# A change to a kernel

A Trainium2 kernel in Tile for eight cores. Each change is traced through the code before it is run; then its result is given, and at the end why.

## The inputs

From the reference program:

~~~python
D_MODEL = 1024
BATCH = 1
SEQ = 4096
DEPTH = 2
N_HEADS = 16
N_KV_HEADS = 4
HEAD_DIM = 64
GROUP = N_HEADS // N_KV_HEADS
ATTN_WIDTH = N_HEADS * HEAD_DIM
KV_WIDTH = N_KV_HEADS * HEAD_DIM
WINDOW = 128
BLOCK = 128
ATTN_IN = 2 * ATTN_WIDTH + 2 * KV_WIDTH
POOL_WIDTH = D_MODEL
POOL_WINDOWS = (2, 4, 8, 16)
N_POOL_GROUPS = len(POOL_WINDOWS)
POOL_GC = POOL_WIDTH // N_POOL_GROUPS
POOL_IN = 2 * POOL_WIDTH
N_MIXERS = 2
N_A = (DEPTH + 1) // 2
N_B = DEPTH // 2
EPS = 1e-6
kernel_name = "hybrid_swa_sink_multiscale_pool"
_drawn_inputs = setup_float32
def setup_float32(seed: int = 0) -> dict:
    key = jax.random.key(0)
    ks = jax.random.split(key, 12)
    out_scale = 1.0 / math.sqrt(2.0 * DEPTH)
    x = jax.random.normal(ks[0], (BATCH, SEQ, D_MODEL), jnp.float32)
    norm_g = 1.0 + 0.05 * jax.random.normal(ks[1], (DEPTH, D_MODEL), jnp.float32)
    attn_w_in = jax.random.normal(ks[2], (N_A, D_MODEL, ATTN_IN), jnp.float32) * D_MODEL ** -0.5
    attn_sinks = 0.5 * jax.random.normal(ks[3], (N_A, N_HEADS), jnp.float32)
    attn_w_out = jax.random.normal(ks[4], (N_A, ATTN_WIDTH, D_MODEL), jnp.float32) * ATTN_WIDTH ** -0.5 * out_scale
    pool_w_in = jax.random.normal(ks[5], (N_B, D_MODEL, POOL_IN), jnp.float32) * D_MODEL ** -0.5
    pool_w_mix = jax.random.normal(ks[6], (N_B, N_POOL_GROUPS, POOL_GC, POOL_GC), jnp.float32) * POOL_GC ** -0.5
    pool_scale = 1.0 + 0.1 * jax.random.normal(ks[7], (N_B, POOL_WIDTH), jnp.float32)
    pool_w_out = jax.random.normal(ks[8], (N_B, POOL_WIDTH, D_MODEL), jnp.float32) * POOL_WIDTH ** -0.5 * out_scale
    final_g = 1.0 + 0.05 * jax.random.normal(ks[9], (D_MODEL,), jnp.float32)
    return {"x": x, "norm_g": norm_g, "attn_w_in": attn_w_in, "attn_sinks": attn_sinks,
            "attn_w_out": attn_w_out, "pool_w_in": pool_w_in, "pool_w_mix": pool_w_mix,
            "pool_scale": pool_scale, "pool_w_out": pool_w_out, "final_g": final_g}
def setup_float32(seed=0):
    import zlib
    import numpy as np
    out = dict(_drawn_inputs(seed))
    spreads = {}
    factors = {'norm_g': 2.839, 'attn_sinks': 31.392}
    for name, (base, spread) in spreads.items():
        noise = np.random.default_rng([zlib.crc32(name.encode()), seed]).standard_normal(out[name].shape)
        drawn = base * np.exp(spread * noise) if base else spread * noise
        out[name] = __import__('jax').numpy.asarray(drawn.astype(out[name].dtype))
    for name, factor in factors.items():
        out[name] = (out[name] * factor).astype(out[name].dtype)
    return out
def setup_inputs():
    return {k: jnp.asarray(v).astype(jnp.bfloat16) for k, v in setup_float32(0).items()}
~~~

## The kernel

This version passes the check below.

~~~python
from contextlib import ExitStack
import ml_dtypes
import numpy as np
import concourse.bass as bass
from concourse import mybir
from concourse.libnrt import get_dma_mask_from_physical, logical_to_physical_core_id
BF = mybir.dt.bfloat16
F32 = mybir.dt.float32
U8 = mybir.dt.uint8
ALU = mybir.AluOpType
ACTF = mybir.ActivationFunctionType
AX = mybir.AxisListType
ENG = mybir.EngineType
EPS = 1e-6
NCORE = 8
TOK = 512
NB = 4
D = 1024
KT = 8
WINDOWS = (2, 4, 8, 16)
HALO = 16
PW = 130
def input_shard_spec():
    return {}
def _tables():
    bf = ml_dtypes.bfloat16
    ident = np.eye(128, dtype=np.float32).astype(bf)
    qi = np.arange(128)[:, None]
    kj = np.arange(128)[None, :]
    upper = (kj > qi).astype(np.uint8)
    neg = np.zeros((NCORE, 128, 128), np.float32)
    neg[0] = -1e28
    ratio = np.ones((NCORE, 4, HALO), np.float32)
    for g, w in enumerate(WINDOWS):
        for t in range(HALO):
            ratio[0, g, t] = w / min(t + 1, w)
    ratio = np.broadcast_to(ratio[:, None], (NCORE, 128, 4, HALO)).reshape(NCORE, 128, 4 * HALO)
    return ident, upper, neg.astype(bf), np.ascontiguousarray(ratio)
def _rank_of(arm):
    return arm.logical % NCORE
def _route(arm, rank):
    dst = logical_to_physical_core_id(arm.logical - arm.logical % NCORE + rank, arm.node_id_4)
    return dict(
        pid=dst % NCORE,
        routing_id=arm.pa.rid,
        dma_engine_mask=get_dma_mask_from_physical(arm.pa.phys, dst),
    )
def _arrivals_at_root():
    phys = [logical_to_physical_core_id(r, 0) for r in range(NCORE)]
    return sum(bin(get_dma_mask_from_physical(phys[r], phys[0])).count("1") for r in range(1, NCORE))
def kernel(tc, ins, outs):
    nc = tc.nc
    out = outs[0]
    ident_np, upper_np, neg_np, ratio_np = _tables()
    ident_d = nc.inline_tensor(ident_np, name="c_ident")
    upper_d = nc.inline_tensor(upper_np, name="c_upper")
    neg_d = nc.inline_tensor(neg_np, name="c_neg")
    ratio_d = nc.inline_tensor(ratio_np, name="c_ratio")
    pid = nc.sync.partition_id()
    x_blk = ins["x"].rearrange("o (n p) d -> n p (o d)", p=128)
    w_in = ins["attn_w_in"].rearrange("o (k p) n -> p (o k) n", p=128)
    w_out = ins["attn_w_out"].rearrange("o (k p) n -> p (o k) n", p=128)
    p_in = ins["pool_w_in"].rearrange("o (k p) n -> p (o k) n", p=128)
    p_mix = ins["pool_w_mix"].rearrange("o g (c p) d -> p (o g) c d", p=128)
    p_out = ins["pool_w_out"].rearrange("o (k p) n -> p (o k) n", p=128)
    out_v = out.rearrange("o (r b p) d -> p b r (o d)", r=NCORE, b=NB)
    top = ExitStack()
    wp = top.enter_context(tc.sbuf_pool(name="persist", bufs=1))
    ident = wp.tile([128, 128], BF, name="ident")
    upper = wp.tile([128, 128], U8, name="upper")
    neg = wp.tile([128, 128], BF, name="neg")
    ones = wp.tile([128, 128], BF, name="ones")
    ratio = wp.tile([128, 4, HALO], F32, name="ratio")
    gb = wp.tile([128, 3, D], BF, name="gb")
    sink_b = wp.tile([128, 16], BF, name="sink_b")
    sink_f = wp.tile([128, 4, 2, 2], F32, name="sink_f")
    scl_b = wp.tile([128, KT], BF, name="scl_b")
    scl = wp.tile([128, KT], F32, name="scl")
    nz = wp.tile([128, 1], F32, name="nz")
    nhalf = wp.tile([128, 1], F32, name="nhalf")
    x1 = wp.tile([128, NB, D], F32, name="x1")
    wpin = wp.tile([128, KT, 2 * D], BF, name="wpin")
    wmix = wp.tile([128, 4, 2, 256], BF, name="wmix")
    stat = top.enter_context(tc.sbuf_pool(name="stat", bufs=4))
    junkp = top.enter_context(tc.sbuf_pool(name="junk", bufs=2))
    hp = top.enter_context(tc.sbuf_pool(name="hp", bufs=2))
    psA = top.enter_context(tc.psum_pool(name="psA", bufs=2))
    psT = top.enter_context(tc.psum_pool(name="psT", bufs=2))
    def rstd_of(src):
        ss = stat.tile([128, 1], F32, name="ss")
        junk = junkp.tile([128, D], BF, name="junk")
        nc.scalar.activation(junk[:], src, ACTF.Square, accum_out=ss[:])
        ms = stat.tile([128, 1], F32, name="ms")
        nc.vector.tensor_scalar(ms[:], ss[:], 1.0 / D, EPS, ALU.mult, ALU.add)
        rs = stat.tile([128, 1], F32, name="rs")
        nc.gpsimd.tensor_tensor(rs[:], ms[:], nhalf[:], ALU.pow)
        return rs
    nc.gpsimd.memset(nhalf[:], -0.5)
    nc.gpsimd.memset(ones[:], 1.0)
    sched = tc.manual_schedule(engines={ENG.PE})
    sched.__enter__()
    l1 = ExitStack()
    ap = l1.enter_context(tc.sbuf_pool(name="l1", bufs=1))
    ahp = l1.enter_context(tc.sbuf_pool(name="l1h", bufs=2))
    x = ap.tile([128, NB + 1, D], BF, name="x")
    wo = ap.tile([128, KT, D], BF, name="wo")
    QT = ap.tile([128, KT, TOK], BF, name="QT")
    KTt = ap.tile([128, 4, TOK + 128], BF, name="KTt")
    V = ap.tile([128, NB + 1, 256], BF, name="V")
    gate = ap.tile([128, KT, TOK], BF, name="gate")
    GT = ap.tile([128, KT, TOK], BF, name="GT")
    l1w = ExitStack()
    app = l1w.enter_context(tc.sbuf_pool(name="l1w", bufs=1, side="right"))
    hT = app.tile([128, KT, TOK + 128], BF, name="hT")
    wi = app.tile([128, KT, 2560], BF, name="wi")
    nc.scalar.dma_start(out=ident[:], in_=ident_d[:, :])
    nc.scalar.dma_start(out=gb[:, 0], in_=ins["norm_g"][0:1, :].broadcast_to([128, D]))
    for p in range(NB + 1):
        src = pid * NB + (3 - p) if p < 4 else (pid * NB + 31) % 32
        nc.sync.dma_start(out=x[:, p], in_=x_blk[bass.ds(src, 1)].rearrange("n p d -> p (n d)"))
    nc.scalar.dma_start(out=wi[:, :, 1280:1536], in_=w_in[:, :, 1280:1536])
    nc.scalar.dma_start(out=wi[:, :, 1024:1280], in_=w_in[:, :, 1024:1280])
    nc.sync.dma_start(out=wi[:, :, 0:512], in_=w_in[:, :, 0:512])
    nc.sync.dma_start(out=wi[:, :, 512:1024], in_=w_in[:, :, 512:1024])
    nc.sync.dma_start(out=sink_b[:], in_=ins["attn_sinks"][0:1, :].broadcast_to([128, 16]))
    nc.sync.dma_start(out=upper[:], in_=upper_d[:, :])
    nc.sync.dma_start(out=neg[:], in_=neg_d[bass.ds(pid, 1)].rearrange("n p d -> p (n d)"))
    nc.sync.dma_start(out=wi[:, :, 1536:2048], in_=w_in[:, :, 1536:2048])
    nc.sync.dma_start(out=wi[:, :, 2048:2560], in_=w_in[:, :, 2048:2560])
    nc.sync.dma_start(out=wo[:], in_=w_out)
    nc.sync.dma_start(out=gb[:, 1], in_=ins["norm_g"][1:2, :].broadcast_to([128, D]))
    nc.sync.dma_start(out=wpin[:, :, 0:D], in_=p_in[:, :, 0:D])
    nc.sync.dma_start(out=wpin[:, :, D:], in_=p_in[:, :, D:])
    nc.sync.dma_start(out=wmix[:], in_=p_mix)
    nc.sync.dma_start(out=ratio[:].rearrange("p a b -> p (a b)"), in_=ratio_d[bass.ds(pid, 1)].rearrange("n p d -> p (n d)"))
    nc.sync.dma_start(out=scl_b[:], in_=ins["pool_scale"].rearrange("o (k p) -> p (o k)", p=128))
    nc.sync.dma_start(out=gb[:, 2], in_=ins["final_g"].rearrange("(o d) -> o d", o=1).broadcast_to([128, D]))
    nc.vector.tensor_copy(sink_f[:].rearrange("p kv s j -> p kv j s"), sink_b[:].rearrange("p (kv j s) -> p kv j s", kv=4, j=2))
    nc.vector.tensor_scalar(scl[:], scl_b[:], 0.5, None, ALU.mult)
    nc.vector.tensor_scalar(nz[:], neg[:, 0:1], 0.0, None, ALU.is_equal)
    def normed_T(src, g, dst, evac):
        rs = rstd_of(src)
        h = hp.tile([128, D], BF, name="h")
        nc.vector.scalar_tensor_tensor(h[:], src, rs[:], g, ALU.mult, ALU.mult)
        def transposes():
            tr = psT.tile([128, KT, 128], BF, name="tr")
            for k in range(KT):
                nc.tensor.transpose(tr[:, k], h[:, k * 128:(k + 1) * 128], ident[:])
            evac(dst, tr[:])
        return transposes
    def acc_tile():
        return psA.tile([128, 512], F32, name="acc")
    def vproj(p):
        acc = acc_tile()
        for k in range(KT):
            nc.tensor.matmul(acc[:, :256], lhsT=hT[:, k, p * 128:(p + 1) * 128], rhs=wi[:, k, 1280:1536], start=k == 0, stop=k == KT - 1)
        nc.vector.tensor_copy(V[:, p], acc[:, :256])
    def kproj(i, lo, n):
        acc = acc_tile()
        for k in range(KT):
            nc.tensor.matmul(acc[:, :n], lhsT=wi[:, k, 1024 + i * 128:1024 + (i + 1) * 128], rhs=hT[:, k, lo:lo + n], start=k == 0, stop=k == KT - 1)
        for s in range(2):
            r = slice(s * 64, (s + 1) * 64)
            nc.scalar.copy(KTt[0:64, 2 * i + s, lo:lo + n], acc[r, :n])
            nc.vector.tensor_copy(KTt[64:128, 2 * i + s, lo:lo + n], acc[r, :n])
    def qproj(t):
        acc = acc_tile()
        for k in range(KT):
            nc.tensor.matmul(acc[:], lhsT=wi[:, k, t * 128:(t + 1) * 128], rhs=hT[:, k, 0:TOK], start=k == 0, stop=k == KT - 1)
        nc.scalar.mul(QT[:, t], acc[:], 0.125)
    def zproj(t):
        acc = acc_tile()
        for k in range(KT):
            nc.tensor.matmul(acc[:], lhsT=wi[:, k, 1536 + t * 128:1536 + (t + 1) * 128], rhs=hT[:, k, 0:TOK], start=k == 0, stop=k == KT - 1)
        th = junkp.tile([128, 512], F32, name="th")
        nc.scalar.activation(th[:], acc[:], ACTF.Tanh, scale=0.5)
        nc.vector.scalar_tensor_tensor(gate[:, t], th[:], 1.0, acc[:], ALU.add, ALU.mult)
    upper_b = upper[:].unsqueeze(1).broadcast_to([128, 4, 128])
    def s_unit(psS, n):
        p, kv = n // 4, n % 4
        S = psS.tile([128, 2, 2, 256], F32, name="S")
        for j in range(2):
            for s in range(2):
                r = slice(s * 64, (s + 1) * 64)
                q = QT[r, 2 * kv + j, p * 128:(p + 1) * 128]
                if p == 3:
                    nc.tensor.matmul(S[:, s, j, 128:256], lhsT=ones[r], rhs=neg[r], start=True, stop=False)
                    nc.tensor.matmul(S[:, s, j, 128:256], lhsT=q, rhs=KTt[r, kv, 512:640], start=False, stop=True)
                    nc.tensor.matmul(S[:, s, j, 0:128], lhsT=q, rhs=KTt[r, kv, 384:512], start=True, stop=True)
                else:
                    nc.tensor.matmul(S[:, s, j], lhsT=q, rhs=KTt[r, kv, p * 128:p * 128 + 256], start=True, stop=True)
        Sh = S[:].rearrange("p s j k -> p (s j) k")
        nc.vector.copy_predicated(Sh[:, :, 0:128], upper_b, Sh[:, :, 128:256])
        nc.vector.tensor_copy(Sh[:, :, 128:129], sink_f[:, kv].rearrange("p s j -> p (s j)").unsqueeze(2))
        nm = stat.tile([128, 4], F32, name="nm")
        nc.vector.tensor_reduce(nm[:], Sh[:, :, 0:129], AX.X, ALU.max, negate=True)
        den = stat.tile([128, 4], F32, name="den")
        P = ahp.tile([128, 4, PW], BF, name="P")
        for h in range(4):
            nc.scalar.activation(P[:, h, 0:129], Sh[:, h, 0:129], ACTF.Exp, bias=nm[:, h:h + 1], accum_out=den[:, h:h + 1])
        rc = stat.tile([128, 4], F32, name="rc")
        nc.vector.reciprocal(rc[:], den[:])
        for h in range(4):
            nc.vector.tensor_scalar(P[:, h, 0:128], P[:, h, 0:128], rc[:, h:h + 1], 0.5, ALU.mult, ALU.mult)
        return P
    def t_unit(P):
        tr = psT.tile([128, KT, 128], BF, name="tr")
        for h in range(4):
            nc.tensor.transpose(tr[:, h], P[:, h, 0:128], ident[:])
        PT = ahp.tile([128, 4, 128], BF, name="PT")
        nc.scalar.copy(PT[:], tr[:, 0:4])
        Pc = ahp.tile([128, 4, 128], BF, name="Pc")
        Pp = ahp.tile([128, 4, 128], BF, name="Pp")
        nc.gpsimd.affine_select(Pp[:], PT[:], [[0, 4], [-1, 128]], ALU.is_gt, 0.0, base=0, channel_multiplier=1)
        nc.gpsimd.affine_select(Pc[:], PT[:], [[0, 4], [1, 128]], ALU.is_ge, 0.0, base=0, channel_multiplier=-1)
        return Pp, Pc
    def pv_unit(n, Pp, Pc):
        p, kv = n // 4, n % 4
        O = acc_tile()
        for prev in (True, False):
            for s in range(2):
                r = slice(s * 64, (s + 1) * 64)
                rhs = (Pp if prev else Pc)[:, 2 * s:2 * s + 2]
                nc.tensor.matmul(O[r, 0:256], lhsT=V[:, p + 1 if prev else p, kv * 64:(kv + 1) * 64], rhs=rhs, start=prev, stop=not prev)
        cols = slice(p * 128, (p + 1) * 128)
        nc.vector.tensor_tensor(GT[:, 2 * kv:2 * kv + 2, cols], O[:, 0:256].rearrange("p (j q) -> p j q", j=2), gate[:, 2 * kv:2 * kv + 2, cols], ALU.mult)
    def outproj(p, n):
        acc = acc_tile()
        for t in range(8):
            nc.tensor.matmul(acc[:], lhsT=GT[:, t, p * 128:(p + 1) * 128], rhs=wo[:, t, n * 512:(n + 1) * 512], start=t == 0, stop=t == 7)
        nc.vector.tensor_tensor(x1[:, 3 - p, n * 512:(n + 1) * 512], acc[:], x[:, p, n * 512:(n + 1) * 512], ALU.add)
    evac_act = lambda dst, src: nc.scalar.copy(dst, src)
    evac_dve = lambda dst, src: nc.vector.tensor_copy(dst, src)
    trs = []
    for p in range(NB + 1):
        trs.append(normed_T(x[:, p], gb[:, 0], hT[:, :, p * 128:(p + 1) * 128], evac_act if p % 2 else evac_dve))
        trs[p]()
        if p:
            vproj(p - 1)
    vproj(4)
    for i in range(2):
        kproj(i, 0, 512)
        kproj(i, 512, 128)
    psS_cm = ExitStack()
    psS = psS_cm.enter_context(tc.psum_pool(name="psS", bufs=2))
    Ps = {}
    PTs = {}
    qproj(0)
    qproj(1)
    Ps[0] = s_unit(psS, 0)
    qproj(2)
    qproj(3)
    Ps[1] = s_unit(psS, 1)
    l2 = ExitStack()
    l2u = ExitStack()
    st = {}
    def open_l2():
        l1w.close()
        bp = l2.enter_context(tc.sbuf_pool(name="l2a", bufs=1, side="right", reuse_waits="tile"))
        st["h2T"] = bp.tile([128, KT, TOK], BF, name="h2T")
        st["gate2"] = bp.tile([128, KT, TOK], BF, name="gate2")
        bp = l2u.enter_context(tc.sbuf_pool(name="l2u", bufs=1, side="right", reuse_waits="tile"))
        st["uT"] = bp.tile([128, KT, HALO + TOK], F32, name="uT")
        st["tail"] = bp.tile([128, KT, HALO], F32, name="tail")
        st["halos"] = bp.tile([128, NCORE, KT, HALO], F32, name="halos")
        st["hsel"] = bp.tile([128, KT, HALO], F32, name="hsel")
    def h2norm(b):
        h2T = st["h2T"]
        return normed_T(x1[:, b], gb[:, 1], h2T[:, :, b * 128:(b + 1) * 128], evac_act)
    def uproj(c, a, e):
        n = e - a
        acc = acc_tile()
        per = 512 // n
        for q in range(per):
            for k in range(KT):
                nc.tensor.matmul(acc[:, q * n:(q + 1) * n], lhsT=wpin[:, k, (c + q) * 128:(c + q + 1) * 128], rhs=st["h2T"][:, k, a:e], start=k == 0, stop=k == KT - 1)
        nc.scalar.copy(st["uT"][:, c:c + per, HALO + a:HALO + e], acc[:].rearrange("p (q n) -> p q n", n=n))
    def zproj2(c, a, e):
        n = e - a
        acc = acc_tile()
        per = 512 // n
        for q in range(per):
            for k in range(KT):
                nc.tensor.matmul(acc[:, q * n:(q + 1) * n], lhsT=wpin[:, k, D + (c + q) * 128:D + (c + q + 1) * 128], rhs=st["h2T"][:, k, a:e], start=k == 0, stop=k == KT - 1)
        th = junkp.tile([128, 512], F32, name="th")
        nc.scalar.activation(th[:], acc[:], ACTF.Tanh, scale=0.5)
        nc.vector.scalar_tensor_tensor(st["gate2"][:, c:c + per, a:e], th[:].rearrange("p (q n) -> p q n", n=n), 1.0, acc[:].rearrange("p (q n) -> p q n", n=n), ALU.add, ALU.mult)
    def exchange():
        tail, halos, uT = st["tail"], st["halos"], st["uT"]
        nc.vector.tensor_copy(tail[:], uT[:, :, TOK:TOK + HALO])
        with tc.collective(replica_groups=[list(range(8))], shared_outs=[halos[:]], sems=1) as cc:
            inc = cc.remote_dma_broadcast_einops(halos[:].rearrange("p r k h -> p r (k h)"), tail[:].rearrange("p k h -> p (k h)"), remote_sem=cc.sems[0], repeat="R p f -> S p R f")
            cc.wait_inc(cc.sems[0], inc, acquire=[halos[:]])
        hsel = st["hsel"]
        hflat = halos[:].rearrange("p r k h -> p r (k h)")
        nc.sync.dma_start(out=hsel[:].rearrange("p k h -> p (k h)"), in_=hflat[:, bass.ds((pid + 7) % 8, 1)].rearrange("p n f -> p (n f)"))
    tr2 = {}
    fill = {n: [] for n in range(17)}
    fill[0] = [lambda: zproj(0), lambda: qproj(4), lambda: qproj(5)]
    fill[1] = [lambda: zproj(1), lambda: qproj(6), lambda: qproj(7)]
    fill[2] = [lambda: zproj(2), lambda: zproj(3)]
    fill[3] = [lambda: zproj(4), lambda: zproj(5), lambda: zproj(6), lambda: zproj(7)]
    fill[4] = [open_l2]
    fill[5] = [lambda: outproj(0, 0)]
    fill[6] = [lambda: outproj(0, 1), lambda: tr2.__setitem__(3, h2norm(3))]
    fill[8] = [lambda: tr2[3]()]
    fill[9] = [lambda: outproj(1, 0)]
    fill[10] = [lambda: outproj(1, 1), lambda: tr2.__setitem__(2, h2norm(2))]
    fill[12] = [lambda: tr2[2](), lambda: uproj(0, 256, 512)]
    fill[13] = [lambda: outproj(2, 0), lambda: uproj(2, 256, 512)]
    fill[14] = [lambda: outproj(2, 1), lambda: tr2.__setitem__(1, h2norm(1))]
    fill[15] = [lambda: uproj(4, 256, 512)]
    fill[16] = [lambda: uproj(6, 256, 512)]
    for n in range(17):
        if n < 16:
            PTs[n] = t_unit(Ps[n])
        for f in fill[n]:
            f()
        if n:
            pv_unit(n - 1, *PTs[n - 1])
        if n + 2 < 16:
            Ps[n + 2] = s_unit(psS, n + 2)
    psS_cm.close()
    psB = l2.enter_context(tc.psum_pool(name="psB", bufs=4, reuse_waits="tile"))
    def acc_tile():
        return psB.tile([128, 512], F32, name="accb")
    exchange()
    outproj(3, 0)
    outproj(3, 1)
    tr2[0] = h2norm(0)
    tr2[1]()
    l1.close()
    cp = l2.enter_context(tc.sbuf_pool(name="l2b", bufs=1, reuse_waits="tile"))
    wpout = cp.tile([128, KT, D], BF, name="wpout")
    nc.sync.dma_start(out=wpout[:], in_=p_out)
    up = l2u.enter_context(tc.sbuf_pool(name="l2p", bufs=1, side="right", reuse_waits="tile"))
    pT = up.tile([128, KT, TOK], BF, name="pT")
    y = cp.tile([128, NB, D], BF, name="y")
    recv1 = cp.tile([128, 2, NCORE - 1, D], BF, name="recv1")
    s_a = up.tile([128, 2, HALO + TOK], F32, name="s_a")
    s_b = up.tile([128, 2, HALO + TOK], F32, name="s_b")
    uT, gate2, h2T = st["uT"], st["gate2"], st["h2T"]
    def pool(g, a, e):
        w = WINDOWS[g]
        first = a == 0
        a += HALO
        e += HALO
        cur = uT[:, 2 * g:2 * g + 2]
        bufs = [s_a, s_b]
        step = 1
        while step < w:
            nxt = bufs[0][:]
            bufs.reverse()
            lo = a - (w - 2 * step)
            nc.vector.tensor_tensor(nxt[:, :, lo:e], cur[:, :, lo:e], cur[:, :, lo - step:e - step], ALU.add)
            cur = nxt
            step *= 2
        if first:
            nc.vector.tensor_tensor(cur[:, :, HALO:2 * HALO], cur[:, :, HALO:2 * HALO], ratio[:, g].unsqueeze(1).broadcast_to([128, 2, HALO]), ALU.mult)
        nc.vector.scalar_tensor_tensor(pT[:, 2 * g:2 * g + 2, a - HALO:e - HALO], cur[:, :, a:e], 1.0 / w, uT[:, 2 * g:2 * g + 2, a:e], ALU.mult, ALU.subtract)
    def mix(g, a, e):
        acc = acc_tile()
        for dc in range(2):
            for cc in range(2):
                nc.tensor.matmul(acc[:, dc * 256:(dc + 1) * 256], lhsT=wmix[:, g, cc, dc * 128:(dc + 1) * 128], rhs=pT[:, 2 * g + cc, a:e], start=cc == 0, stop=cc == 1)
        for dc in range(2):
            c = 2 * g + dc
            nc.vector.scalar_tensor_tensor(h2T[:, c, a:e], acc[:, dc * 256:(dc + 1) * 256], scl[:, c:c + 1], gate2[:, c, a:e], ALU.mult, ALU.mult)
    def final(b):
        for n in range(2):
            acc = acc_tile()
            for k in range(KT):
                nc.tensor.matmul(acc[:], lhsT=h2T[:, k, b * 128:(b + 1) * 128], rhs=wpout[:, k, n * 512:(n + 1) * 512], start=k == 0, stop=k == KT - 1)
            nc.vector.tensor_tensor(x1[:, b, n * 512:(n + 1) * 512], acc[:], x1[:, b, n * 512:(n + 1) * 512], ALU.add)
        rs = rstd_of(x1[:, b])
        nc.vector.scalar_tensor_tensor(y[:, b], x1[:, b], rs[:], gb[:, 2], ALU.mult, ALU.mult)
    total = _arrivals_at_root()
    def ship(blocks, recv, stream):
        with tc.collective(replica_groups=[list(range(NCORE))], shared_outs=[recv[:]], sems=2, stream=stream) as cc:
            for arm in tc.SwitchCoreId([ENG.Pool, ENG.SP]):
                rank = _rank_of(arm)
                for q, b in enumerate(blocks):
                    if rank:
                        cc.remote_dma(recv[:, q, rank - 1], y[:, b], remote_sem=cc.sems[q], **_route(arm, 0))
                    else:
                        if q == 0:
                            cc.wait_entry_barrier(synchronizes=[recv[:]])
                        cc.wait_inc(cc.sems[q], total, acquire=[recv[:, q]])
                        nc.sync.dma_start(out=out_v[:, b, 0], in_=y[:, b])
                        nc.sync.dma_start(out=out_v[:, b, 1:NCORE], in_=recv[:, q])
    for c in range(0, 8, 4):
        uproj(c, 128, 256)
    tr2[0]()
    for g in (3, 2, 1, 0):
        pool(g, 256, 512)
    for c in range(0, 8, 4):
        uproj(c, 0, 128)
    for c in range(0, 8, 2):
        zproj2(c, 256, 512)
    for g in (3, 2, 1, 0):
        mix(g, 256, 512)
    nc.vector.tensor_scalar(uT[:, :, 0:HALO], st["hsel"][:], nz[:], None, ALU.mult)
    final(3)
    for g in (3, 2, 1, 0):
        pool(g, 0, 256)
    final(2)
    ship((3, 2), recv1, "early")
    for c in range(0, 8, 2):
        zproj2(c, 0, 256)
    for g in (3, 2, 1, 0):
        mix(g, 0, 256)
    final(1)
    final(0)
    l2u.close()
    rp = l2.enter_context(tc.sbuf_pool(name="l2r", bufs=1, side="right", reuse_waits="tile"))
    recv2 = rp.tile([128, 2, NCORE - 1, D], BF, name="recv2")
    ship((1, 0), recv2, "last")
    sched.__exit__(None, None, None)
    l2.close()
    top.close()
~~~

## The check

Each version is built for the chip and then run in the instruction-level simulator with its race detector on. The run must end, and the outputs must be finite and agree with the reference within bounds. A version can fail by a data race, a semaphore race, a deadlock, NaN or inf, wrong values, a read of memory that it has not written, or a refusal by the build. The simulator fills memory that was never written with NaN and refuses most reads of bytes that still belong to an earlier tile. Tile gives a tile its slot at its first write; tiles of one tag take their slots in the order in which the code first writes them, while other ready work may be reordered; a deadlock over slots is found when the kernel is built.

## Change 1, to the kernel above

~~~diff
--- before.py
+++ after.py
@@ -114,17 +114,22 @@
     hT = app.tile([128, KT, TOK + 128], BF, name="hT")
     wi = app.tile([128, KT, 2560], BF, name="wi")
     nc.scalar.dma_start(out=ident[:], in_=ident_d[:, :])
+    nc.scalar.dma_start(out=upper[:], in_=upper_d[:, :])
+    nc.scalar.dma_start(out=sink_b[:], in_=ins["attn_sinks"][0:1, :].broadcast_to([128, 16]))
     nc.scalar.dma_start(out=gb[:, 0], in_=ins["norm_g"][0:1, :].broadcast_to([128, D]))
-    for p in range(NB + 1):
+    def load_x(p):
         src = pid * NB + (3 - p) if p < 4 else (pid * NB + 31) % 32
         nc.sync.dma_start(out=x[:, p], in_=x_blk[bass.ds(src, 1)].rearrange("n p d -> p (n d)"))
-    nc.scalar.dma_start(out=wi[:, :, 1280:1536], in_=w_in[:, :, 1280:1536])
-    nc.scalar.dma_start(out=wi[:, :, 1024:1280], in_=w_in[:, :, 1024:1280])
+    load_x(0)
+    load_x(1)
+    nc.sync.dma_start(out=wi[:, :, 1280:1536], in_=w_in[:, :, 1280:1536])
+    load_x(2)
+    load_x(3)
+    load_x(4)
+    nc.sync.dma_start(out=neg[:], in_=neg_d[bass.ds(pid, 1)].rearrange("n p d -> p (n d)"))
+    nc.sync.dma_start(out=wi[:, :, 1024:1280], in_=w_in[:, :, 1024:1280])
     nc.sync.dma_start(out=wi[:, :, 0:512], in_=w_in[:, :, 0:512])
     nc.sync.dma_start(out=wi[:, :, 512:1024], in_=w_in[:, :, 512:1024])
-    nc.sync.dma_start(out=sink_b[:], in_=ins["attn_sinks"][0:1, :].broadcast_to([128, 16]))
-    nc.sync.dma_start(out=upper[:], in_=upper_d[:, :])
-    nc.sync.dma_start(out=neg[:], in_=neg_d[bass.ds(pid, 1)].rearrange("n p d -> p (n d)"))
     nc.sync.dma_start(out=wi[:, :, 1536:2048], in_=w_in[:, :, 1536:2048])
     nc.sync.dma_start(out=wi[:, :, 2048:2560], in_=w_in[:, :, 2048:2560])
     nc.sync.dma_start(out=wo[:], in_=w_out)
@@ -135,9 +140,6 @@
     nc.sync.dma_start(out=ratio[:].rearrange("p a b -> p (a b)"), in_=ratio_d[bass.ds(pid, 1)].rearrange("n p d -> p (n d)"))
     nc.sync.dma_start(out=scl_b[:], in_=ins["pool_scale"].rearrange("o (k p) -> p (o k)", p=128))
     nc.sync.dma_start(out=gb[:, 2], in_=ins["final_g"].rearrange("(o d) -> o d", o=1).broadcast_to([128, D]))
-    nc.vector.tensor_copy(sink_f[:].rearrange("p kv s j -> p kv j s"), sink_b[:].rearrange("p (kv j s) -> p kv j s", kv=4, j=2))
-    nc.vector.tensor_scalar(scl[:], scl_b[:], 0.5, None, ALU.mult)
-    nc.vector.tensor_scalar(nz[:], neg[:, 0:1], 0.0, None, ALU.is_equal)
     def normed_T(src, g, dst, evac):
         rs = rstd_of(src)
         h = hp.tile([128, D], BF, name="h")
@@ -154,15 +156,16 @@
         acc = acc_tile()
         for k in range(KT):
             nc.tensor.matmul(acc[:, :256], lhsT=hT[:, k, p * 128:(p + 1) * 128], rhs=wi[:, k, 1280:1536], start=k == 0, stop=k == KT - 1)
-        nc.vector.tensor_copy(V[:, p], acc[:, :256])
-    def kproj(i, lo, n):
-        acc = acc_tile()
-        for k in range(KT):
-            nc.tensor.matmul(acc[:, :n], lhsT=wi[:, k, 1024 + i * 128:1024 + (i + 1) * 128], rhs=hT[:, k, lo:lo + n], start=k == 0, stop=k == KT - 1)
+        nc.vector.tensor_scalar(V[:, p], acc[:, :256], 0.5, None, ALU.mult)
+    def kproj(psS, i):
+        acc = psS.tile([128, 2, 2, 256], F32, name="S")[:].rearrange("p a b c -> p (a b c)")
+        for lo, n in ((0, 512), (512, 128)):
+            for k in range(KT):
+                nc.tensor.matmul(acc[:, lo:lo + n], lhsT=wi[:, k, 1024 + i * 128:1024 + (i + 1) * 128], rhs=hT[:, k, lo:lo + n], start=k == 0, stop=k == KT - 1)
         for s in range(2):
             r = slice(s * 64, (s + 1) * 64)
-            nc.scalar.copy(KTt[0:64, 2 * i + s, lo:lo + n], acc[r, :n])
-            nc.vector.tensor_copy(KTt[64:128, 2 * i + s, lo:lo + n], acc[r, :n])
+            nc.scalar.copy(KTt[0:64, 2 * i + s], acc[r, 0:640])
+            nc.vector.tensor_copy(KTt[64:128, 2 * i + s], acc[r, 0:640])
     def qproj(t):
         acc = acc_tile()
         for k in range(KT):
@@ -200,8 +203,7 @@
             nc.scalar.activation(P[:, h, 0:129], Sh[:, h, 0:129], ACTF.Exp, bias=nm[:, h:h + 1], accum_out=den[:, h:h + 1])
         rc = stat.tile([128, 4], F32, name="rc")
         nc.vector.reciprocal(rc[:], den[:])
-        for h in range(4):
-            nc.vector.tensor_scalar(P[:, h, 0:128], P[:, h, 0:128], rc[:, h:h + 1], 0.5, ALU.mult, ALU.mult)
+        nc.gpsimd.tensor_tensor(P[:, :, 0:128], P[:, :, 0:128], rc[:].unsqueeze(2).broadcast_to([128, 4, 128]), ALU.mult)
         return P
     def t_unit(P):
         tr = psT.tile([128, KT, 128], BF, name="tr")
@@ -231,18 +233,19 @@
         nc.vector.tensor_tensor(x1[:, 3 - p, n * 512:(n + 1) * 512], acc[:], x[:, p, n * 512:(n + 1) * 512], ALU.add)
     evac_act = lambda dst, src: nc.scalar.copy(dst, src)
     evac_dve = lambda dst, src: nc.vector.tensor_copy(dst, src)
-    trs = []
+    psS_cm = ExitStack()
+    psS = psS_cm.enter_context(tc.psum_pool(name="psS", bufs=2))
+    trs = [normed_T(x[:, p], gb[:, 0], hT[:, :, p * 128:(p + 1) * 128], evac_act if p % 2 else evac_dve) for p in range(2)]
     for p in range(NB + 1):
-        trs.append(normed_T(x[:, p], gb[:, 0], hT[:, :, p * 128:(p + 1) * 128], evac_act if p % 2 else evac_dve))
         trs[p]()
+        if p + 2 < NB + 1:
+            trs.append(normed_T(x[:, p + 2], gb[:, 0], hT[:, :, (p + 2) * 128:(p + 3) * 128], evac_act if p % 2 else evac_dve))
         if p:
             vproj(p - 1)
     vproj(4)
-    for i in range(2):
-        kproj(i, 0, 512)
-        kproj(i, 512, 128)
-    psS_cm = ExitStack()
-    psS = psS_cm.enter_context(tc.psum_pool(name="psS", bufs=2))
+    kproj(psS, 0)
+    kproj(psS, 1)
+    nc.vector.tensor_copy(sink_f[:].rearrange("p kv s j -> p kv j s"), sink_b[:].rearrange("p (kv j s) -> p kv j s", kv=4, j=2))
     Ps = {}
     PTs = {}
     qproj(0)
@@ -259,6 +262,8 @@
         bp = l2.enter_context(tc.sbuf_pool(name="l2a", bufs=1, side="right", reuse_waits="tile"))
         st["h2T"] = bp.tile([128, KT, TOK], BF, name="h2T")
         st["gate2"] = bp.tile([128, KT, TOK], BF, name="gate2")
+        st["wpout"] = bp.tile([128, KT, D], BF, name="wpout")
+        nc.sync.dma_start(out=st["wpout"][:], in_=p_out)
         bp = l2u.enter_context(tc.sbuf_pool(name="l2u", bufs=1, side="right", reuse_waits="tile"))
         st["uT"] = bp.tile([128, KT, HALO + TOK], F32, name="uT")
         st["tail"] = bp.tile([128, KT, HALO], F32, name="tail")
@@ -296,68 +301,75 @@
         nc.sync.dma_start(out=hsel[:].rearrange("p k h -> p (k h)"), in_=hflat[:, bass.ds((pid + 7) % 8, 1)].rearrange("p n f -> p (n f)"))
     tr2 = {}
     fill = {n: [] for n in range(17)}
-    fill[0] = [lambda: zproj(0), lambda: qproj(4), lambda: qproj(5)]
-    fill[1] = [lambda: zproj(1), lambda: qproj(6), lambda: qproj(7)]
-    fill[2] = [lambda: zproj(2), lambda: zproj(3)]
-    fill[3] = [lambda: zproj(4), lambda: zproj(5), lambda: zproj(6), lambda: zproj(7)]
-    fill[4] = [open_l2]
-    fill[5] = [lambda: outproj(0, 0)]
-    fill[6] = [lambda: outproj(0, 1), lambda: tr2.__setitem__(3, h2norm(3))]
-    fill[8] = [lambda: tr2[3]()]
-    fill[9] = [lambda: outproj(1, 0)]
-    fill[10] = [lambda: outproj(1, 1), lambda: tr2.__setitem__(2, h2norm(2))]
-    fill[12] = [lambda: tr2[2](), lambda: uproj(0, 256, 512)]
-    fill[13] = [lambda: outproj(2, 0), lambda: uproj(2, 256, 512)]
-    fill[14] = [lambda: outproj(2, 1), lambda: tr2.__setitem__(1, h2norm(1))]
-    fill[15] = [lambda: uproj(4, 256, 512)]
-    fill[16] = [lambda: uproj(6, 256, 512)]
+    fill[0] = [lambda: qproj(4), lambda: qproj(5), None, lambda: zproj(0)]
+    fill[1] = [lambda: qproj(6), lambda: qproj(7), None, lambda: zproj(1)]
+    fill[2] = [lambda: zproj(2), None, lambda: zproj(3)]
+    fill[3] = [lambda: zproj(4), None, lambda: zproj(5)]
+    fill[4] = [lambda: zproj(6), None, lambda: zproj(7), open_l2]
+    fill[6] = [lambda: outproj(0, 0), None, lambda: outproj(0, 1), lambda: tr2.__setitem__(3, h2norm(3))]
+    fill[9] = [lambda: tr2[3](), None]
+    fill[10] = [lambda: outproj(1, 0), None, lambda: outproj(1, 1), lambda: tr2.__setitem__(2, h2norm(2))]
+    fill[12] = [None, lambda: tr2[2]()]
+    fill[13] = [lambda: uproj(0, 256, 512), None, lambda: uproj(2, 256, 512)]
+    fill[14] = [lambda: outproj(2, 0), None, lambda: outproj(2, 1), lambda: tr2.__setitem__(1, h2norm(1))]
+    fill[15] = [lambda: uproj(4, 256, 512), None, lambda: uproj(6, 256, 512)]
+    fill[16] = [lambda: zproj2(0, 256, 512)]
     for n in range(17):
+        if n + 2 < 16 and n > 0:
+            Ps[n + 2] = s_unit(psS, n + 2)
+        mark = fill[n].index(None) if None in fill[n] else 0
+        for f in fill[n][:mark]:
+            f()
+        if n == 0:
+            Ps[2] = s_unit(psS, 2)
         if n < 16:
             PTs[n] = t_unit(Ps[n])
-        for f in fill[n]:
-            f()
+        for f in fill[n][mark:]:
+            if f:
+                f()
         if n:
             pv_unit(n - 1, *PTs[n - 1])
-        if n + 2 < 16:
-            Ps[n + 2] = s_unit(psS, n + 2)
     psS_cm.close()
     psB = l2.enter_context(tc.psum_pool(name="psB", bufs=4, reuse_waits="tile"))
     def acc_tile():
         return psB.tile([128, 512], F32, name="accb")
+    nc.vector.tensor_scalar(scl[:], scl_b[:], 0.5, None, ALU.mult)
+    nc.vector.tensor_scalar(nz[:], neg[:, 0:1], 0.0, None, ALU.is_equal)
     exchange()
     outproj(3, 0)
     outproj(3, 1)
     tr2[0] = h2norm(0)
     tr2[1]()
+    for c in range(2, 8, 2):
+        zproj2(c, 256, 512)
+    tr2[0]()
     l1.close()
     cp = l2.enter_context(tc.sbuf_pool(name="l2b", bufs=1, reuse_waits="tile"))
-    wpout = cp.tile([128, KT, D], BF, name="wpout")
-    nc.sync.dma_start(out=wpout[:], in_=p_out)
+    wpout = st["wpout"]
     up = l2u.enter_context(tc.sbuf_pool(name="l2p", bufs=1, side="right", reuse_waits="tile"))
     pT = up.tile([128, KT, TOK], BF, name="pT")
     y = cp.tile([128, NB, D], BF, name="y")
-    recv1 = cp.tile([128, 2, NCORE - 1, D], BF, name="recv1")
-    s_a = up.tile([128, 2, HALO + TOK], F32, name="s_a")
-    s_b = up.tile([128, 2, HALO + TOK], F32, name="s_b")
+    recv = cp.tile([128, NB, NCORE - 1, D], BF, name="recv")
+    s_a = [up.tile([128, 2, HALO + 256], F32, name=f"s_a{i}") for i in range(2)]
+    s_b = [up.tile([128, 2, HALO + 256], F32, name=f"s_b{i}") for i in range(2)]
     uT, gate2, h2T = st["uT"], st["gate2"], st["h2T"]
-    def pool(g, a, e):
+    def pool(g, a):
         w = WINDOWS[g]
-        first = a == 0
-        a += HALO
-        e += HALO
-        cur = uT[:, 2 * g:2 * g + 2]
-        bufs = [s_a, s_b]
+        eng = nc.gpsimd if g in (1, 3) else nc.vector
+        src = uT[:, 2 * g:2 * g + 2, a:a + HALO + 256]
+        cur = src
+        bufs = [s_a[g % 2], s_b[g % 2]]
         step = 1
         while step < w:
             nxt = bufs[0][:]
             bufs.reverse()
-            lo = a - (w - 2 * step)
-            nc.vector.tensor_tensor(nxt[:, :, lo:e], cur[:, :, lo:e], cur[:, :, lo - step:e - step], ALU.add)
+            lo = HALO - (w - 2 * step)
+            eng.tensor_tensor(nxt[:, :, lo:], cur[:, :, lo:], cur[:, :, lo - step:HALO + 256 - step], ALU.add)
             cur = nxt
             step *= 2
-        if first:
-            nc.vector.tensor_tensor(cur[:, :, HALO:2 * HALO], cur[:, :, HALO:2 * HALO], ratio[:, g].unsqueeze(1).broadcast_to([128, 2, HALO]), ALU.mult)
-        nc.vector.scalar_tensor_tensor(pT[:, 2 * g:2 * g + 2, a - HALO:e - HALO], cur[:, :, a:e], 1.0 / w, uT[:, 2 * g:2 * g + 2, a:e], ALU.mult, ALU.subtract)
+        if a == 0:
+            eng.tensor_tensor(cur[:, :, HALO:2 * HALO], cur[:, :, HALO:2 * HALO], ratio[:, g].unsqueeze(1).broadcast_to([128, 2, HALO]), ALU.mult)
+        nc.vector.scalar_tensor_tensor(pT[:, 2 * g:2 * g + 2, a:a + 256], cur[:, :, HALO:], 1.0 / w, src[:, :, HALO:], ALU.mult, ALU.subtract)
     def mix(g, a, e):
         acc = acc_tile()
         for dc in range(2):
@@ -367,54 +379,62 @@
             c = 2 * g + dc
             nc.vector.scalar_tensor_tensor(h2T[:, c, a:e], acc[:, dc * 256:(dc + 1) * 256], scl[:, c:c + 1], gate2[:, c, a:e], ALU.mult, ALU.mult)
     def final(b):
+        ss = stat.tile([128, 2], F32, name="ss2")
         for n in range(2):
             acc = acc_tile()
             for k in range(KT):
                 nc.tensor.matmul(acc[:], lhsT=h2T[:, k, b * 128:(b + 1) * 128], rhs=wpout[:, k, n * 512:(n + 1) * 512], start=k == 0, stop=k == KT - 1)
             nc.vector.tensor_tensor(x1[:, b, n * 512:(n + 1) * 512], acc[:], x1[:, b, n * 512:(n + 1) * 512], ALU.add)
-        rs = rstd_of(x1[:, b])
-        nc.vector.scalar_tensor_tensor(y[:, b], x1[:, b], rs[:], gb[:, 2], ALU.mult, ALU.mult)
+            junk = junkp.tile([128, D], BF, name="junk")
+            nc.scalar.activation(junk[:, 0:512], x1[:, b, n * 512:(n + 1) * 512], ACTF.Square, accum_out=ss[:, n:n + 1])
+        sq = stat.tile([128, 1], F32, name="sq")
+        nc.vector.tensor_tensor(sq[:], ss[:, 0:1], ss[:, 1:2], ALU.add)
+        ms = stat.tile([128, 1], F32, name="ms")
+        nc.vector.tensor_scalar(ms[:], sq[:], 1.0 / D, EPS, ALU.mult, ALU.add)
+        rs = stat.tile([128, 1], F32, name="rs")
+        nc.gpsimd.tensor_tensor(rs[:], ms[:], nhalf[:], ALU.pow)
+        for n in range(2):
+            cols = slice(n * 512, (n + 1) * 512)
+            nc.vector.scalar_tensor_tensor(y[:, b, cols], x1[:, b, cols], rs[:], gb[:, 2, cols], ALU.mult, ALU.mult)
     total = _arrivals_at_root()
-    def ship(blocks, recv, stream):
-        with tc.collective(replica_groups=[list(range(NCORE))], shared_outs=[recv[:]], sems=2, stream=stream) as cc:
+    with tc.collective(replica_groups=[list(range(NCORE))], shared_outs=[recv[:]], sems=5, stream="ship") as cc:
+        def ship(b, parts=1):
+            n = D // parts
             for arm in tc.SwitchCoreId([ENG.Pool, ENG.SP]):
                 rank = _rank_of(arm)
-                for q, b in enumerate(blocks):
+                for h in range(parts):
+                    cols = slice(h * n, (h + 1) * n)
+                    sem = cc.sems[b if parts == 1 or h == 0 else NB]
                     if rank:
-                        cc.remote_dma(recv[:, q, rank - 1], y[:, b], remote_sem=cc.sems[q], **_route(arm, 0))
+                        cc.remote_dma(recv[:, b, rank - 1, cols], y[:, b, cols], remote_sem=sem, **_route(arm, 0))
                     else:
-                        if q == 0:
+                        if b == 3:
                             cc.wait_entry_barrier(synchronizes=[recv[:]])
-                        cc.wait_inc(cc.sems[q], total, acquire=[recv[:, q]])
-                        nc.sync.dma_start(out=out_v[:, b, 0], in_=y[:, b])
-                        nc.sync.dma_start(out=out_v[:, b, 1:NCORE], in_=recv[:, q])
-    for c in range(0, 8, 4):
-        uproj(c, 128, 256)
-    tr2[0]()
-    for g in (3, 2, 1, 0):
-        pool(g, 256, 512)
-    for c in range(0, 8, 4):
-        uproj(c, 0, 128)
-    for c in range(0, 8, 2):
-        zproj2(c, 256, 512)
-    for g in (3, 2, 1, 0):
-        mix(g, 256, 512)
-    nc.vector.tensor_scalar(uT[:, :, 0:HALO], st["hsel"][:], nz[:], None, ALU.mult)
-    final(3)
-    for g in (3, 2, 1, 0):
-        pool(g, 0, 256)
-    final(2)
-    ship((3, 2), recv1, "early")
-    for c in range(0, 8, 2):
-        zproj2(c, 0, 256)
-    for g in (3, 2, 1, 0):
-        mix(g, 0, 256)
-    final(1)
-    final(0)
+                        cc.wait_inc(sem, total, acquire=[recv[:, b, :, cols]])
+                        nc.sync.dma_start(out=out_v[:, b, 0, cols], in_=y[:, b, cols])
+                        nc.sync.dma_start(out=out_v[:, b, 1:NCORE, cols], in_=recv[:, b, :, cols])
+        for c in range(0, 8, 2):
+            uproj(c, 0, 256)
+        for g in (3, 2, 1, 0):
+            pool(g, 256)
+        nc.vector.tensor_scalar(uT[:, :, 0:HALO], st["hsel"][:], nz[:], None, ALU.mult)
+        for c in range(0, 8, 2):
+            zproj2(c, 0, 256)
+        for g in (3, 2, 1, 0):
+            mix(g, 256, 512)
+        for g in (3, 2, 1, 0):
+            pool(g, 0)
+        final(3)
+        ship(3)
+        final(2)
+        ship(2)
+        for g in (3, 2, 1, 0):
+            mix(g, 0, 256)
+        final(1)
+        ship(1)
+        final(0)
+        ship(0, 2)
+    sched.__exit__(None, None, None)
     l2u.close()
-    rp = l2.enter_context(tc.sbuf_pool(name="l2r", bufs=1, side="right", reuse_waits="tile"))
-    recv2 = rp.tile([128, 2, NCORE - 1, D], BF, name="recv2")
-    ship((1, 0), recv2, "last")
-    sched.__exit__(None, None, None)
     l2.close()
     top.close()
~~~

### Trace

1. The diff, hunk by hunk.
 - DMA order: `upper`, `sink_b` move to the scalar queue; the slices 1280:1536 and 1024:1280 of `wi` move to sync, where `load_x` and `neg` are reordered.
 - The three small vector operations on `sink_f`, `scl`, `nz` move later.
 - `vproj` scales V by 0.5; `kproj` takes a tile of tag `S` in `psS`, columns 0:640.
 - `s_unit`: four vector scalings become one gpsimd multiply of P by `rc`.
 - Prologue: `psS` opens earlier, and `normed_T` runs two blocks ahead.
 - `open_l2`: `wpout` is allocated and loaded there.
 - Attention loop: new `fill` lists with a `None` mark; `s_unit(n + 2)` moves to the top of the iteration for n > 0.
 - After the loop: `zproj2` and `tr2[0]()` move earlier; one `recv` of four blocks; split `s_a`, `s_b`; `pool` in halves of 256 with gpsimd for g = 1, 3.
 - `final`: two half sums `ss2`; `ship` per block in one collective with five semaphores.

2. Moved DMAs. Each of `upper`, `sink_b`, `neg` and the `wi` slices still has one load, and each load is traced before its reader. `wi[:, :, 1280:1536]` precedes `vproj`, and `wi[:, :, 1024:1280]` precedes `kproj`. `sink_f` is written after `kproj(psS, 1)` and first read in `s_unit(psS, 0)`, which follows. `scl` and `nz` are read only in `mix` and in the scaling of `hsel`, both later. No reader precedes its writer here.

3. Factor 0.5. The old line multiplied P by rc and 0.5; the new code has rc alone on P and 0.5 on V. The product PV is the same, and 0.5 is exact in BF. The gpsimd multiply has P in SBUF, `rc` in SBUF broadcast to `[128, 4, 128]`, and no PSUM operand, so that engine can reach all its operands.

4. `kproj` in PSUM. A tag `S` tile is 2*2*256*4 = 4096 bytes, two banks. Group 0:512 fills bank 0 of it, and 512:640 lies in bank 1, so neither matmul crosses a bank and each `start` clears only its own bank. The Trainium skill's PSUM page limits one matmul to one bank; that holds. Banks: psA 2, psT 2, psS 2*2 = 4, total 8. The readers `acc[r, 0:640]` come after both groups.

5. Prologue. trs[0] and trs[1] are made first; trip p = 0 transposes block 0 and makes trs[2]; trip 2 makes trs[4]; trips 3 and 4 make none. Tag `h` has two slots: h for block 2 needs the release of block 0, whose transposes `trs[0]()` precede it. This closes on the order of the two lines.

6. Slots in the attention loop. Could `P` with two slots deadlock, now that `s_unit(n+2)` precedes `t_unit(n)`? P[2] takes the slot of P[0], which the transposes of `t_unit(Ps[0])` release. Those follow the matmuls of S[2] on the PE, but do not depend on P[2]; the exponentials on ScalarE may wait while other ready work goes on. S[4] needs S[2] released, hence P[2] written, hence `t_unit(0)`, which is earlier on the PE. The chain goes backward only, so no cycle forms.

7. Who writes QT before each `s_unit`? It reads `q = QT[r, 2 * kv + j, p * 128:(p + 1) * 128]`.
 - Before the loop: `qproj(0)`, `qproj(1)`, then `s_unit(psS, 0)`, kv = 0, QT 0 and 1; then `qproj(2)`, `qproj(3)`, then unit 1 with QT 2 and 3. Written.
 - n = 0: the first test requires `n > 0` and is false. mark = 2; `qproj(4)`, `qproj(5)` run, then `Ps[2] = s_unit(psS, 2)`, kv = 2, QT 4 and 5. Written.
 - n = 1: the first statement is `Ps[n + 2] = s_unit(psS, n + 2)`, so unit 3: p = 0, kv = 3, reading QT 6 and 7, columns 0:128. Only afterwards does `for f in fill[n][:mark]` run `fill[1]`, whose first entries are `qproj(6)` and `qproj(7)`.

8. Could something else have written QT 6 and 7, or could the order be mended? `QT[:, t]` is written only in `qproj`, and the calls with t = 6, 7 appear only in `fill[1]`. `manual_schedule(engines={ENG.PE})` keeps the PE in the code's order, so the S[3] matmuls with `lhsT=q` are placed ahead of the projection matmuls. Dependencies follow traced accesses; a later write of QT 6 becomes a write after a read, not a source of the read. QT is a `bufs=1` tile of the `l1` pool, already holding its slot since `qproj(0)`, so the read lands in its own tile, in bytes never written: 2 KiB per partition for t = 6, 7. The simulator holds NaN there.

9. Consequence. All four heads of unit 3 get scores from unwritten stationary data on every core and every schedule. Without a guard, those NaN would reach P[3], `pv_unit(3)`, GT 6 and 7 for block p = 0, then x1 block 3 and the output. Units 7, 11 and 15 read QT 6 and 7 after `fill[1]` and are sound.

10. The other fill entries. Gates: `pv_unit(0)` at n = 1 needs gates 0, 1, written by the fills of 0 and 1; `pv_unit(3)` at n = 4 needs 6, 7, written in `fill[4]` before it. `open_l2` stands after `zproj(7)`, the last reader of hT and wi. `outproj(1, 0)` at n = 10 needs units 4 to 7, complete at n = 8. The `uproj` calls at 13 and 15 follow `tr2[3]` and `tr2[2]`.

11. Space after `l1.close()`, per partition, in bytes. Persist 60768 with small tiles padded to 32; stat 8 tags * 4 * 32 = 1024; junk 8192; hp 4096; l2a 32768; l2u 22016; l2b 8192 + 57344 = 65536; l2p 8192 + 4*2176 = 16896. The sum is 211296, against about 208 KiB. It fits, with about 1,500 bytes left.

12. Tail. `pool` for w = 16 starts at lo = 2 and reads from 1, inside the 272 columns; later steps have lo = 4, 8+..., each behind written columns: step 2 lo = 4 reads from 2. For a = 0 the halo is filled from `hsel` before. `ship` uses sems 3, 2, 1, 0, and 4 for the second half of block 0, each waited once at `total`. How one collective holds several core switches is not printed, so that stays open.

13. Weighing. The read of QT 6 and 7 before `qproj(6)` is certain on every schedule and comes early in the run, ahead of anything open in step 12. The forecast is a read of never written memory; its nearest rival label is NaN, which is how the same read would show if it were noticed only through its values.

Verdict before the run: it reads memory that it has not written, or goes out of bounds (chance of passing: 3 in 100).

### Result

The version read memory that it had not written, or went out of bounds.

~~~text
concourse.bass_interp.WorkerFailure: Worker process crashed during simulation: 1 (exit code 1), 2 (exit code 1), 3 (exit code 1), 4 (exit code 1), 5 (exit code 1), 6 (exit code 1), 7 (exit code 1), 8 (exit code 1)
Worker 1 raised RuntimeError: Attempt to read data for sbuf tensor QT_141 (id: 23) accessed memory that's uninitialized
(The other workers' errors are in this exception's `raised`, and on stderr.)
~~~

## Trying a fix

Steps 7 and 8 found it: `QT_141`, the tensor that worker 1's line calls uninitialized, is `QT`, read by unit 3 at n = 1. Unit 3 has to follow `qproj(6)` and `qproj(7)`, as unit 2 already follows its projections; later units keep the early place.

~~~diff
--- before.py
+++ after.py
@@ -316,11 +316,11 @@
     fill[16] = [lambda: zproj2(0, 256, 512)]
     for n in range(17):
-        if n + 2 < 16 and n > 0:
+        if n + 2 < 16 and n > 1:
             Ps[n + 2] = s_unit(psS, n + 2)
         mark = fill[n].index(None) if None in fill[n] else 0
         for f in fill[n][:mark]:
             f()
-        if n == 0:
-            Ps[2] = s_unit(psS, 2)
+        if n < 2:
+            Ps[n + 2] = s_unit(psS, n + 2)
         if n < 16:
             PTs[n] = t_unit(Ps[n])
~~~

Trips 0 and 1 now write QT 4 to 7 before units 2 and 3 read them, and each unit is still made once, in order. S[3] needs only P[1] written, and P[3] needs `t_unit(1)`, which follows without needing P[3], so no slot cycle forms. No space is added. The open risk is the tail that the early stop hid, chiefly five semaphores and several core switches in one collective. Chance of passing: 82 in 100.

The patched version passed the check.

The pass confirms that units 2 and 3 now read written QT slices and that the tail hidden by the early stop meets the check; the patched version was not run on a chip. The patch cures the fault and gives up unit 3's lead over two projections. Moving `qproj(6)` and `qproj(7)` to `fill[0]` is another place. "S[3] needs only P[1] written" holds for its slot alone: its matmuls also need `QT` 6 and 7.

## Why change 1 failed

The rule comes from the code's own order: a read traced ahead of its only writer has no write to wait for. In the passing kernel `s_unit(psS, n + 2)` stood at the end of the trip, after all of `fill[n]`, which protected it.

A chip would be harmed too (not run): scores of one query block would come from leftover bytes and pass through P, GT and x1 into the output.

The trace in hindsight. The forecast was right. Step 7 decided it, by running trip n = 1 by hand, and step 8 closed off any other writer. The recounted numbers hold: the slices give 2 * 1024 bytes per partition (unit 3 reads 512 of them, columns 0:128 of each), the banks 2 + 2 + 4, the space 211296 against about 208 KiB. Step 12 left open how one collective holds several core switches, which rests on unprinted builder code; the patched version keeps that form, so the check accepts it, though nothing is shown for a chip. The same pass bears out step 6, with unit 3 now later in its trip, and shows that the tiles of step 11 fit, without showing the exact sum. No second fault appeared.

To carry over. When a software-pipelined loop moves a unit ahead of its trip's fill work, list for each early trip which slices the unit reads and which fill entry first writes them; a guard for trip 0 says nothing about trip 1.
